# A change to a kernel

A Trainium2 kernel in Tile. Each change is traced through the code before it is run; then its result is given, and at the end why.

## The inputs

From the reference program:

~~~python
D_MODEL = 1024
BATCH = 1
SEQ = 256
DEPTH = 1
CONV_WIDTH = D_MODEL
CONV_K = 3
SSM_EXPAND = 2
D_INNER = SSM_EXPAND * D_MODEL
SSM_HEAD_DIM = 64
SSM_HEADS = D_INNER // SSM_HEAD_DIM
SSM_GROUPS = 4
SSM_STATE = 128
SSM_CONV_K = 4
SSM_CHUNK = 256
D_XBC = D_INNER + 2 * SSM_GROUPS * SSM_STATE
N_EXPERTS = 32
TOP_K = 4
D_FF = D_MODEL
SWIGLU_LIMIT = 7.0
SWIGLU_ALPHA = 1.702
MOE_BLOCK = 256
EPS = 1e-6
N_MOD = 6
IN_SIZES = (CONV_WIDTH, CONV_WIDTH, CONV_WIDTH, D_INNER, D_XBC, SSM_HEADS, D_MODEL, D_MODEL)
IN_SPLITS = tuple(int(s) for s in np.cumsum(IN_SIZES)[:-1])
D_IN_PROJ = int(sum(IN_SIZES))
kernel_name = 'hybrid_shortconv_ssd_moe_adaln'
_drawn_inputs = setup_inputs
def setup_inputs(seed: int = 0) -> dict:
    key = jax.random.key(seed)
    k = jax.random.split(key, 24)
    n = lambda kk, shape, s: jax.random.normal(kk, shape, jnp.float32) * s
    dt0 = jnp.exp(jax.random.uniform(k[8], (DEPTH, SSM_HEADS), jnp.float32,
                                     np.log(1e-3), np.log(1e-1)))
    return {
        'x': n(k[0], (BATCH, SEQ, D_MODEL), 1.0),
        'c': n(k[1], (BATCH, D_MODEL), 1.0),
        'w_ada': n(k[2], (DEPTH, D_MODEL, N_MOD * D_MODEL), 0.5 * D_MODEL ** -0.5),
        'b_ada': n(k[3], (DEPTH, N_MOD * D_MODEL), 0.02),
        'g_mix': 1.0 + n(k[4], (DEPTH, D_MODEL), 0.05),
        'w_in': n(k[5], (DEPTH, D_MODEL, D_IN_PROJ), D_MODEL ** -0.5),
        'w_sconv': n(k[6], (DEPTH, CONV_K, CONV_WIDTH), CONV_K ** -0.5),
        'w_sconv_out': n(k[7], (DEPTH, CONV_WIDTH, D_MODEL), CONV_WIDTH ** -0.5),
        'w_ssm_conv': n(k[9], (DEPTH, SSM_CONV_K, D_XBC), SSM_CONV_K ** -0.5),
        'b_ssm_conv': n(k[10], (DEPTH, D_XBC), 0.02),
        'dt_bias': dt0 + jnp.log(-jnp.expm1(-dt0)),
        'a_log': jnp.log(jax.random.uniform(k[11], (DEPTH, SSM_HEADS), jnp.float32, 1.0, 16.0)),
        'd_skip': 1.0 + n(k[12], (DEPTH, SSM_HEADS), 0.05),
        'g_ssm_norm': 1.0 + n(k[13], (DEPTH, D_INNER), 0.05),
        'w_ssm_out': n(k[14], (DEPTH, D_INNER, D_MODEL), D_INNER ** -0.5),
        'w_o': n(k[15], (DEPTH, D_MODEL, D_MODEL), D_MODEL ** -0.5),
        'g_ffn': 1.0 + n(k[16], (DEPTH, D_MODEL), 0.05),
        'w_router': n(k[17], (DEPTH, D_MODEL, N_EXPERTS), D_MODEL ** -0.5),
        'b_router': n(k[18], (DEPTH, N_EXPERTS), 0.01),
        'w_gu': n(k[19], (DEPTH, N_EXPERTS, D_MODEL, 2 * D_FF), D_MODEL ** -0.5),
        'b_gu': n(k[20], (DEPTH, N_EXPERTS, 2 * D_FF), 0.02),
        'w_down': n(k[21], (DEPTH, N_EXPERTS, D_FF, D_MODEL), D_FF ** -0.5),
        'b_down': n(k[22], (DEPTH, N_EXPERTS, D_MODEL), 0.02),
        'g_final': 1.0 + n(k[23], (D_MODEL,), 0.05),
    }
def setup_inputs(seed=0):
    import zlib
    import numpy as np
    out = dict(_drawn_inputs(seed))
    spreads = {}
    factors = {'b_ssm_conv': 8.0,
     'd_skip': 7.838,
     'g_ssm_norm': 4.299,
     'b_router': 14.235,
     'b_gu': 8.0,
     'b_down': 21.494}
    for name, (base, spread) in spreads.items():
        noise = np.random.default_rng([zlib.crc32(name.encode()), seed]).standard_normal(out[name].shape)
        drawn = base * np.exp(spread * noise) if base else spread * noise
        out[name] = __import__('jax').numpy.asarray(drawn.astype(out[name].dtype))
    for name, factor in factors.items():
        out[name] = (out[name] * factor).astype(out[name].dtype)
    return out
~~~

## The kernel

This version passes the check below. Parts that the changes do not touch are left out, as marked.

~~~python
from contextlib import ExitStack
import concourse.bass as bass
import concourse.tile as tile
from concourse import mybir
from concourse.masks import make_identity
from concourse._compat import with_exitstack
F32 = mybir.dt.float32
I32 = mybir.dt.int32
AF = mybir.ActivationFunctionType
ALU = mybir.AluOpType
PSUM = bass.MemoryType.PSUM
P = 128
D = 1024
T = 256
NE = 32
# ... lines 16 to 21 stand in the diff
    return bass.AP(tensor=ap_1d.tensor, offset=ap_1d.offset, ap=[[0, P], [1, n]])
@with_exitstack
def hybrid_block(ctx: ExitStack, tc: tile.TileContext, x, c, w_ada, b_ada, g_mix, w_main, w_dt,
                 w_gate, w_sconv, w_sconv_out, w_ssm_conv, b_ssm_conv, dt_bias, a_log, d_skip,
                 g_ssm_norm, w_ssm_out, w_o, g_ffn, w_router, b_router, w_gu, b_gu, w_down,
                 b_down, g_final, out):
    nc = tc.nc
    ctx.enter_context(tc.manual_schedule(engines=set(MANUAL)))
    def pool(name, bufs=1, side=None, space=None):
        kw = dict(name=name, bufs=bufs, reuse_waits="tile")
        if side is not None:
            kw["side"] = side
        if space is not None:
            kw["space"] = space
        return tc.tile_pool(**kw)
    const = ctx.enter_context(pool("const", side="left"))
    ring_a = ctx.enter_context(pool("ring_a", side="left"))
    slots = [(ring_a, f"ra{i}") for i in range(5)]
    ring_pos = [0]
    def grow_ring(new):
        i = ring_pos[0] % len(slots)
        slots[:] = new + slots[i:] + slots[:i]
        ring_pos[0] = 0
    def wtile(shape, nm):
        pl, tag = slots[ring_pos[0] % len(slots)]
        ring_pos[0] += 1
        return pl.tile(shape, F32, tag=tag, name=nm)
    def wload(shape, src, nm):
# ... lines 50 to 63 stand in the diff
    nc.gpsimd.iota(slot_id, pattern=[[1, T]], base=0, channel_multiplier=0,
                   allow_small_or_imprecise_dtypes=True)
    eps_c = const.tile([P, 1], F32, name="eps_c")
    nc.gpsimd.memset(eps_c, EPS)
# ... lines 68 to 79 stand in the diff
        return ps.tile(list(shape), F32, tag="aux", name=nm, bufs=2)
    def ptr(nm, shape):
        return ps.tile(list(shape), F32, tag="tr", name=nm, bufs=2)
    v1 = ssd.tile([96, P], F32, name="v1")
    v2 = ssd.tile([96, P], F32, name="v2")
    C0, BA0, GM0, SW0, CB0, GN0 = 0, 8, 24, 32, 56, 80
    nc.sync.dma_start(v1[C0:C0 + 8], c.rearrange("o (r p) -> (o r) p", p=P))
    nc.sync.dma_start(v1[BA0:BA0 + 16], b_ada[:, 0:2048].rearrange("o (r p) -> (o r) p", p=P))
    nc.sync.dma_start(v1[GM0:GM0 + 8], g_mix.rearrange("o (r p) -> (o r) p", p=P))
    xx = ssd.tile([P, 4, D], F32, tag="xst", name="xx")
    x_t, xn = xx[:, 0:2], xx[:, 2:4]
    for tb in range(2):
        nc.scalar.dma_start(x_t[:, tb], x[0, tb * P:(tb + 1) * P])
    nc.scalar.dma_start(v1[SW0:SW0 + 24], w_sconv[0].rearrange("t (r p) -> (t r) p", p=P))
    nc.scalar.dma_start(v1[CB0:CB0 + 24], b_ssm_conv.rearrange("o (r p) -> (o r) p", p=P))
    nc.scalar.dma_start(v1[GN0:GN0 + 16], g_ssm_norm.rearrange("o (r p) -> (o r) p", p=P))
    nc.scalar.dma_start(v2, w_ssm_conv[0].rearrange("t (r p) -> (t r) p", p=P))
    badar = keep.tile([P, 3, 512], F32, tag="vs", name="badar")
    for r in range(4):
        nc.scalar.dma_start(
# ... lines 100 to 108 stand in the diff
    wdt_t = ssd.tile([P, 8, NH], F32, name="wdt_t")
    nc.scalar.dma_start(wdt_t, w_dt)
    def load_ada(g):
        return [wload([P, 2, 2048],
                      w_ada[0, 256 * i:256 * i + 256, 2048 * g:2048 * g + 2048]
                      .rearrange("(k p) n -> p k n", p=P), f"wada{g}_{i}") for i in range(4)]
# ... lines 115 to 130 stand in the diff
    for tb in range(2):
        nc.vector.tensor_scalar(xn[:, tb], x_t[:, tb], rs[:, tb:tb + 1], None, op0=ALU.mult)
    def ada(g, w):
        pm = paux(f"pada{g}", [P, 512])
        for i in range(4):
            for k in range(2):
                kk = 2 * i + k
                for r in range(4):
                    nc.tensor.matmul(pm[32 * r:32 * r + 32],
                                     cond[:, kk:kk + 1].to_broadcast([P, 32]),
                                     w[i][:, k, 512 * r:512 * r + 512],
                                     start=(kk == 0), stop=(kk == 7))
        s = keep.tile([P, 512], F32, name=f"smod{g}")
        nc.vector.tensor_tensor(s, pm, badar[:, g], op=ALU.add)
        return s
    smod0 = ada(0, ada0)
# ... lines 147 to 156 stand in the diff
    for kp in range(4):
        xp = pmm(f"xp{kp}")
        for a in range(2):
            for tb in range(2):
                k = 2 * kp + a
                nc.tensor.transpose(xp[:, a, tb * P:tb * P + P], xn[:, tb, k * P:k * P + P], ident)
        for a in range(2):
            k = 2 * kp + a
            nc.scalar.activation(hT[:, k], xp[:, a], AF.Identity, bias=mflat[:, k:k + 1],
                                 scale=gsc[:, k:k + 1])
    def load_main(j, nm):
        return wload([P, 8, 512], w_main[j], nm)
    def proj(dst, w, c0, m=P):
        for k in range(8):
            nc.tensor.matmul(dst, w[:, k, c0:c0 + m], hT[:, k], start=(k == 0), stop=(k == 7))
    xs = ssd.tile([P, 16, T], F32, name="xs")
    bcx = ssd.tile([P, 8, T], F32, name="bcx")
    def conv_pair(w, c0, ch, dsts):
        pm = pmm(f"pc{ch}")
        for a in range(2):
            proj(pm[:, a], w, c0 + P * a)
        xb = tmp.tile([P, 2, T + 3], F32, name="xb")
        nc.gpsimd.memset(xb[:, :, 0:3], 0.0)
        nc.scalar.activation(xb[:, :, 3:], pm, AF.Copy)
        for a in range(2):
            t = tmp.tile([P, T], F32, name="cv")
            nc.vector.tensor_scalar(t, xb[:, a, 3:3 + T], v2t[:, 72 + ch + a:73 + ch + a], None,
                                    op0=ALU.mult)
            for j in range(3):
                col = 24 * j + ch + a
                nc.vector.scalar_tensor_tensor(t, xb[:, a, j:j + T], v2t[:, col:col + 1], t,
                                               op0=ALU.mult, op1=ALU.add)
            nc.scalar.activation(dsts[a], t, AF.Silu, bias=v1t[:, CB0 + ch + a:CB0 + ch + a + 1])
# ... lines 190 to 193 left out
            conv_pair(w, 256 * q, 16 + i, [bcx[:, i], bcx[:, i + 1]])
    pdt = paux("pdt", [NH, T])
    proj(pdt, wdt_t, 0, NH)
    dtx = ssd.tile([NH, T], F32, name="dtx")
    nc.vector.tensor_scalar(dtx, pdt, dtb, None, op0=ALU.add)
    dz = ssd.tile([NH, T], F32, name="dz")
    nc.vector.scalar_tensor_tensor(dz, dtx, -1.0, dtx, op0=ALU.mult, op1=ALU.min)
    nc.scalar.activation(dz, dz, AF.Exp)
    du = ssd.tile([NH, T], F32, name="du")
# ... lines 203 to 209 stand in the diff
    nc.vector.tensor_scalar(dc, du, -1.0, None, op0=ALU.add)
    nc.vector.tensor_tensor(dc, dz, dc, op=ALU.subtract)
    nc.vector.reciprocal(du, du)
    nc.vector.tensor_tensor(dc, dc, du, op=ALU.mult)
    nc.vector.tensor_tensor(dl, dl, dc, op=ALU.add)
    dtv = ssd.tile([NH, T], F32, name="dtv")
    nc.vector.scalar_tensor_tensor(dtv, dtx, 0.0, dl, op0=ALU.max, op1=ALU.add)
    nc.vector.tensor_scalar(dc, dtv, na, None, op0=ALU.mult)
    nc.vector.memset(dz, 1.0)
    acum = ssd.tile([NH, T], F32, name="acum")
    nc.vector.tensor_tensor_scan(acum, dz, dc, 0.0, op0=ALU.mult, op1=ALU.add)
    dac_p = ptr("dac_p", [P, 4, NH])
# ... lines 222 to 230 stand in the diff
        w = load_main(10 + j, f"wxs{j}")
        for q in range(2):
            i = 4 * j + 2 * q
            conv_pair(w, 256 * q, i, [xs[:, i], xs[:, i + 1]])
    smod1 = ada(1, load_ada(1))
    yz = keep.tile([P, 16, T], F32, name="yz")
    cbm = ssd.tile([P, 4, 384], F32, name="cbm")
    xst = ssd.tile([P, 2, 2048], F32, name="xst")
    def cb_group(g):
# ... lines 240 to 242 left out
        nc.vector.tensor_tensor(cbm[:, g, 0:P], pcb[:, 0:P], upper, op=ALU.mult)
        nc.vector.tensor_copy(cbm[:, g, P:256], pcb[:, P:256])
        nc.vector.tensor_tensor(cbm[:, g, 256:384], pcb[:, 256:384], upper, op=ALU.mult)
    def xs_tok(i):
        pt = ptr(f"xst{i}", [P, 2, 2, P])
        for a in range(2):
            for tb in range(2):
                nc.tensor.transpose(pt[:, tb, a], xs[:, i + a, tb * P:tb * P + P], ident)
        nc.scalar.activation(xst[:, :, P * i:P * i + 256], pt.rearrange("p t a c -> p t (a c)"),
                             AF.Copy)
# ... lines 253 to 264 left out
    def ssd_scores(hp):
        g = hp // 4
        pa = paux(f"pa{hp}", [P, 2, T])
        for a in range(2):
            h = 2 * hp + a
            nc.tensor.matmul(pa[:, a], ident[:NH, h:h + 1].to_broadcast([NH, P]), acum,
                             start=True, stop=True)
        sg = tmp.tile([P, 2, 384], F32, name="sg")
        for a in range(2):
            h = 2 * hp + a
            nc.vector.tensor_scalar(sg[:, a, 0:256], pa[:, a], dac[:, 0, h:h + 1], 0.0,
                                    op0=ALU.subtract, op1=ALU.min)
            nc.vector.tensor_scalar(sg[:, a, 256:384], pa[:, a, P:T], dac[:, 1, h:h + 1], 0.0,
                                    op0=ALU.subtract, op1=ALU.min)
        nc.scalar.activation(sg, sg, AF.Exp)
        for a in range(2):
            h = 2 * hp + a
            nc.vector.scalar_tensor_tensor(sg[:, a, 0:256], sg[:, a, 0:256], dac[:, 2, h:h + 1],
                                           cbm[:, g, 0:256], op0=ALU.mult, op1=ALU.mult)
            nc.vector.scalar_tensor_tensor(sg[:, a, 256:384], sg[:, a, 256:384],
                                           dac[:, 3, h:h + 1], cbm[:, g, 256:384],
                                           op0=ALU.mult, op1=ALU.mult)
        scores[hp] = sg
    sqs = {}
    def ssd_y(hp):
        g = hp // 4
        sg = scores.pop(hp)
        py = paux(f"py{hp}", [P, T])
        for a in range(2):
            ch = P * hp + 64 * a
            nc.tensor.matmul(py[64 * a:64 * a + 64, :], xst[:, 0, ch:ch + 64], sg[:, a, 0:256],
                             start=True, stop=False)
        for a in range(2):
            ch = P * hp + 64 * a
            nc.tensor.matmul(py[64 * a:64 * a + 64, P:T], xst[:, 1, ch:ch + 64],
                             sg[:, a, 256:384], start=False, stop=True)
        yd = tmp.tile([P, T], F32, name="yd")
        nc.vector.scalar_tensor_tensor(yd, xs[:, hp], dsk[:, hp:hp + 1], py,
                                       op0=ALU.mult, op1=ALU.add)
        nc.vector.tensor_tensor(yz[:, hp], yd, yz[:, hp], op=ALU.mult)
        if hp % 4 == 0:
            sqs[g] = ssd.tile([P, 4, T], F32, tag="bcx", name="sq")
        nc.scalar.activation(sqs[g][:, hp % 4], yz[:, hp], AF.Square)
        if hp % 4 == 3:
            pn = paux(f"pn{g}", [P, T])
            for i in range(4):
                nc.tensor.matmul(pn, ones, sqs[g][:, i], start=(i == 0), stop=(i == 3))
            rg = tmp.tile([P, T], F32, name="rg")
            rsqrt_mean(rg, pn, 512)
            for i in range(4):
                ch = 4 * g + i
                nc.vector.scalar_tensor_tensor(yz[:, ch], yz[:, ch], v1t[:, GN0 + ch:GN0 + ch + 1],
                                               rg, op0=ALU.mult, op1=ALU.mult)
    vs = keep.tile([P, 8, T], F32, name="vs")
    wsb = wsx = wsc = None
    for ch in range(8):
# ... lines 321 to 329 left out
        sb = tmp.tile([P, T], F32, name="sb")
        nc.scalar.activation(sb, pm[:, 0], AF.Copy)
        ub = tmp.tile([P, T + 2], F32, name="ub")
        nc.gpsimd.memset(ub[:, 0:2], 0.0)
        nc.vector.tensor_tensor(ub[:, 2:], sb, pm[:, 1], op=ALU.mult)
        t = tmp.tile([P, T], F32, name="sct")
        nc.vector.tensor_scalar(t, ub[:, 2:2 + T], v1t[:, SW0 + 16 + ch:SW0 + 17 + ch], None,
                                op0=ALU.mult)
        for j in range(2):
            col = SW0 + 8 * j + ch
            nc.vector.scalar_tensor_tensor(t, ub[:, j:j + T], v1t[:, col:col + 1], t,
                                           op0=ALU.mult, op1=ALU.add)
# ... lines 342 to 346 left out
        nc.vector.tensor_tensor(vs[:, ch], t, pmc, op=ALU.mult)
        ssd_y(2 * ch)
    ssd_y(15)
    early.close()
    merge = ExitStack()
    mg = merge.enter_context(pool("mg", bufs=2, side="right"))
    ring_b = ctx.enter_context(pool("ring_b", side="left"))
    grow_ring([(ring_b, f"rb{i}") for i in range(2)])
    mT = mg.tile([P, 8, T], F32, name="mT", bufs=1)
    for cp in range(4):
# ... lines 357 to 359 left out
        for a in range(2):
            ch = 2 * cp + a
            cs = slice(P * a, P * a + P)
            pg = pmm(f"pg{ch}")
            for s in range(2):
                for k in range(8):
                    nc.tensor.matmul(pg[:, s], wg[:, k, s, cs], hT[:, k], start=(k == 0),
                                     stop=(k == 7))
            py = pmm(f"pyab{ch}")
            for k in range(8):
                nc.tensor.matmul(py[:, 0], wa[:, k, cs], vs[:, k], start=(k == 0), stop=(k == 7))
            for k in range(16):
                nc.tensor.matmul(py[:, 1], wb[:, k, cs], yz[:, k], start=(k == 0), stop=(k == 15))
            sg = mg.tile([P, 2, T], F32, name="sgm")
            nc.scalar.activation(sg, pg, AF.Sigmoid)
            nc.vector.tensor_tensor(sg, sg, py, op=ALU.mult)
            nc.vector.tensor_tensor(mT[:, ch], sg[:, 0], sg[:, 1], op=ALU.add)
    wo = [wload([P, 4, D], w_o[0, 512 * i:512 * i + 512].rearrange("(k p) n -> p k n", p=P),
                f"wo{i}") for i in range(2)]
    moe_c = ctx.enter_context(pool("moe_c", side="left"))
    bcs = keep.tile([P, 3, D], F32, tag="yz", name="bcs")
    gt2 = moe_c.tile([P, D], F32, name="gt2")
    nc.scalar.dma_start(bcs[:, 2], rows_bcast(g_ffn, D))
    for i, (sm, r) in enumerate(((smod1, 0), (smod1, 2), (smod2, 0), (smod2, 2))):
        for hh in range(2):
            pb = paux(f"pb{i}{hh}", [P, 512])
            col = 32 * (r + hh)
            nc.tensor.matmul(pb, ident[:, col:col + 1].to_broadcast([P, P]), sm, start=True,
                             stop=True)
            if i == 2:
                nc.vector.scalar_tensor_tensor(bcs[:, 2, 512 * hh:512 * hh + 512], pb, 1.0,
                                               bcs[:, 2, 512 * hh:512 * hh + 512], op0=ALU.add,
                                               op1=ALU.mult)
            else:
# ... lines 394 to 402 stand in the diff
    rs2 = const.tile([P, 2], F32, name="rs2")
    wr = mg.tile([P, 8, NE], F32, name="wr", bufs=1)
    nc.scalar.dma_start(wr, w_router[0].rearrange("(p k) e -> p k e", k=8))
    br = mg.tile([P, NE], F32, name="br", bufs=1)
    nc.scalar.dma_start(br, rows_bcast(b_router, NE))
    bgu = moe_c.tile([P, 512], F32, name="bgu")
    for q in range(4):
        nc.scalar.dma_start(bgu[32 * q:32 * q + 32], b_gu[0, :, 512 * q:512 * q + 512])
    lg = const.tile([P, 2, NE], F32, name="lg")
    mask = const.tile([P, 2, NE], F32, name="mask")
    wt = const.tile([P, 2, NE], F32, name="wt")
    posm = const.tile([P, 2, NE], F32, name="posm")
    m8 = const.tile([P, 2, 8], F32, name="m8")
    nmx = const.tile([P, 2], F32, name="nmx")
    sm = const.tile([P, 2], F32, name="sm")
    for tb in range(2):
        for hh in range(2):
            po = pmm(f"po{tb}{hh}", (P, 512))
            for k in range(8):
                nc.tensor.matmul(po, mT[:, k, tb * P:tb * P + P],
                                 wo[k // 4][:, k % 4, 512 * hh:512 * hh + 512],
                                 start=(k == 0), stop=(k == 7))
# ... lines 425 to 435 stand in the diff
                                bcs[:, 1].rearrange("t (p k) -> t p k", k=8), op=ALU.add)
        for kq in range(2):
            pt = ptr(f"h2T{tb}{kq}", [P, 4, P])
            for k in range(4):
                nc.tensor.transpose(pt[:, k], h2[:, tb, 4 * kq + k], ident)
            nc.scalar.activation(h2T[:, 4 * kq:4 * kq + 4, tb], pt, AF.Copy)
        pl = paux(f"pl{tb}", [P, NE])
        for k in range(8):
            nc.tensor.matmul(pl, h2T[:, k, tb], wr[:, k], start=(k == 0), stop=(k == 7))
        nc.vector.tensor_tensor(lg[:, tb], pl, br, op=ALU.add)
        nc.vector.max(m8[:, tb], lg[:, tb])
        nc.vector.tensor_scalar(nmx[:, tb:tb + 1], m8[:, tb, 0:1], -1.0, None, op0=ALU.mult)
# ... lines 448 to 450 left out
        nc.scalar.activation(wt[:, tb], lg[:, tb], AF.Exp, bias=nmx[:, tb:tb + 1])
        nc.vector.scalar_tensor_tensor(wt[:, tb], wt[:, tb], 1.0, mask[:, tb], op0=ALU.mult,
                                       op1=ALU.mult, accum_out=sm[:, tb:tb + 1])
        nc.vector.reciprocal(sm[:, tb:tb + 1], sm[:, tb:tb + 1])
        nc.vector.tensor_scalar(wt[:, tb], wt[:, tb], sm[:, tb:tb + 1], None, op0=ALU.mult)
    pp = paux("pp", [P, 3, NE])
    nc.tensor.matmul(pp[:, 0], strict, mask[:, 0], start=True, stop=True)
    nc.tensor.matmul(pp[:, 1], strict, mask[:, 1], start=True, stop=False)
    nc.tensor.matmul(pp[:, 1], ones, mask[:, 0], start=False, stop=True)
    nc.tensor.matmul(pp[:, 2], ones, mask[:, 0], start=True, stop=False)
# ... lines 461 to 489 stand in the diff
        g = [wload([P, 2, 2048], gu[:, 2 * i:2 * i + 2], f"wgu{e}_{i}") for i in range(4)]
# ... lines 491 to 513 stand in the diff
            for i, e in enumerate((a, b)):
# ... lines 515 to 528 stand in the diff
            hh = q % 2
            nc.tensor.matmul(pgu[q // 2][64 * hh:64 * hh + 64],
                             ident[:, 32 * q + e:32 * q + e + 1].to_broadcast([P, CAP]), bgu,
                             start=True, stop=False)
        for k in range(8):
            for q in range(4):
                hh = q % 2
# ... lines 536 to 549 stand in the diff
        for q in range(4):
            nc.tensor.transpose(pt[:, q], u[:, q:512:4], ident)
        aT = moe.tile([P, 4, P], F32, name="aT")
        nc.scalar.activation(aT, pt, AF.Copy)
        for h in range(2):
            for q in range(4):
                for dh in range(2):
                    cg = cgs[dh]
# ... lines 558 to 634 stand in the diff
_OUTS = [((1, 256, 1024), 'float32')]
def _layout(inputs):
    import numpy as _np
    a = {k: _np.asarray(v) for k, v in inputs.items()}
    w_in = a.pop('w_in')[0].reshape(8, 128, 10272)
    a['w_main'] = w_in[:, :, :8192].reshape(8, 128, 16, 512).transpose(2, 1, 0, 3)
    a['w_dt'] = w_in[:, :, 8192:8224].transpose(1, 0, 2)
    a['w_gate'] = w_in[:, :, 8224:].reshape(8, 128, 2, 4, 256).transpose(3, 1, 0, 2, 4)
# ... lines 643 to 646 left out
def kernel(**inputs):
# ... lines 648 to 654 left out
    for name, a in _layout(inputs).items():
        arrays[f"in_{name}_dram"] = a
        args.append(nc.dram_tensor(f"in_{name}_dram", a.shape, _mybir.dt.from_np(a.dtype), kind="ExternalInput").ap())
    for i, (shape, dtype) in enumerate(_OUTS):
        dt = _mybir.dt.from_np(_np.dtype(dtype))
        args.append(nc.dram_tensor(f"out_{i}_dram", shape, dt, kind="ExternalOutput").ap())
# ... lines 661 to 665 left out
~~~

## The check

Each version is built for the chip and then run in the instruction-level simulator with its race detector on. The run must end, and the outputs must be finite and agree with the reference within bounds. A version can fail by a data race, a semaphore race, a deadlock, NaN or inf, wrong values, a read of memory that it has not written, or a refusal by the build. The simulator fills memory that was never written with NaN and refuses most reads of bytes that still belong to an earlier tile. Tile gives a tile its slot at its first write; tiles of one tag take their slots in the order in which the code first writes them, while other ready work may be reordered; a deadlock over slots is found when the kernel is built.

## Change 1, to the kernel above

~~~diff
--- before.py
+++ after.py
@@ -16,6 +16,8 @@
 NH = 32
 EPS = 1e-6
 CAP = 64
+XCAP = 32
+LIMIT = 7.0
 IF_ENGINES = (mybir.EngineType.PE, mybir.EngineType.Activation, mybir.EngineType.DVE)
 MANUAL = IF_ENGINES + (mybir.EngineType.Pool,)
 def rows_bcast(ap_1d, n):
@@ -50,14 +52,20 @@
         t = wtile(shape, nm)
         nc.sync.dma_start(t, src)
         return t
+    mixer = ExitStack()
+    keep = mixer.enter_context(pool("keep", side="right"))
+    ps = mixer.enter_context(pool("ps", space=PSUM))
+    early = ExitStack()
+    ssd = early.enter_context(pool("ssd", side="left"))
+    tmp = early.enter_context(pool("tmp", bufs=2, side="left"))
     ident = const.tile([P, P], F32, name="ident")
     make_identity(nc, ident)
-    ones = const.tile([P, P], F32, name="ones")
+    ones = keep.tile([P, P], F32, name="ones")
     nc.gpsimd.memset(ones, 1.0)
-    upper = const.tile([P, P], F32, name="upper")
+    upper = keep.tile([P, P], F32, name="upper")
     nc.gpsimd.affine_select(out=upper, in_=ones, pattern=[[1, P]], compare_op=ALU.is_ge, fill=0.0,
                             base=0, channel_multiplier=-1)
-    strict = const.tile([P, P], F32, name="strict")
+    strict = keep.tile([P, P], F32, name="strict")
     nc.gpsimd.affine_select(out=strict, in_=ones, pattern=[[1, P]], compare_op=ALU.is_gt, fill=0.0,
                             base=0, channel_multiplier=-1)
     slot_id = const.tile([P, T], F32, name="slot_id")
@@ -68,12 +76,6 @@
     def rsqrt_mean(dst, src, n):
         nc.scalar.activation(dst, src, AF.Ln, bias=eps_c, scale=1.0 / n)
         nc.scalar.activation(dst, dst, AF.Exp, bias=0.0, scale=-0.5)
-    mixer = ExitStack()
-    keep = mixer.enter_context(pool("keep", side="right"))
-    ps = mixer.enter_context(pool("ps", space=PSUM))
-    early = ExitStack()
-    ssd = early.enter_context(pool("ssd", side="left"))
-    tmp = early.enter_context(pool("tmp", bufs=2, side="left"))
     def pmm(nm, shape=(P, 2, T)):
         return ps.tile(list(shape), F32, tag="mm", name=nm, bufs=4)
     def paux(nm, shape):
@@ -100,9 +102,9 @@
             badar[32 * r:32 * r + 32],
             bass.AP(tensor=b_ada.tensor, offset=b_ada.offset + 512 * r,
                     ap=[[0, 32], [2048, 3], [1, 512]]))
-    dtb = const.tile([NH, 1], F32, name="dtb")
+    dtb = keep.tile([NH, 1], F32, name="dtb")
     nc.scalar.dma_start(dtb, dt_bias.rearrange("o h -> h o"))
-    alog = const.tile([NH, 1], F32, name="alog")
+    alog = keep.tile([NH, 1], F32, name="alog")
     nc.scalar.dma_start(alog, a_log.rearrange("o h -> h o"))
     dsk_r = ssd.tile([P, NH], F32, name="dsk_r")
     nc.scalar.dma_start(dsk_r, rows_bcast(d_skip, NH))
@@ -115,16 +117,16 @@
     ada0 = load_ada(0)
     v1p = ptr("v1p", [P, 96])
     nc.tensor.transpose(v1p, v1, ident[:96, :96])
-    v1t = const.tile([P, 96], F32, name="v1t")
+    v1t = keep.tile([P, 96], F32, name="v1t")
     nc.vector.tensor_copy(v1t, v1p)
     v2p = ptr("v2p", [P, 96])
     nc.tensor.transpose(v2p, v2, ident[:96, :96])
-    v2t = const.tile([P, 96], F32, name="v2t")
+    v2t = keep.tile([P, 96], F32, name="v2t")
     nc.vector.tensor_copy(v2t, v2p)
-    cond = const.tile([P, 8], F32, name="cond")
+    cond = keep.tile([P, 8], F32, name="cond")
     nc.scalar.activation(cond, v1t[:, C0:C0 + 8], AF.Silu)
-    xss = const.tile([P, 2], F32, name="xss")
-    rs = const.tile([P, 2], F32, name="rs")
+    xss = keep.tile([P, 2], F32, name="xss")
+    rs = keep.tile([P, 2], F32, name="rs")
     for tb in range(2):
         nc.scalar.activation(xn[:, tb], x_t[:, tb], AF.Square, accum_out=xss[:, tb:tb + 1])
     rsqrt_mean(rs, xss, D)
@@ -147,10 +149,10 @@
     mcol_p = ptr("mcol_p", [P, 4, P])
     for q in range(4):
         nc.tensor.transpose(mcol_p[:, q], smod0[:, P * q:P * q + P], ident)
-    mcol = const.tile([P, 4, 4], F32, name="mcol")
+    mcol = keep.tile([P, 4, 4], F32, name="mcol")
     nc.vector.tensor_copy(mcol.rearrange("p r q -> p q r"), mcol_p[:, :, 0:P:32])
     mflat = mcol.rearrange("p r q -> p (r q)")
-    gsc = const.tile([P, 8], F32, name="gsc")
+    gsc = keep.tile([P, 8], F32, name="gsc")
     nc.vector.scalar_tensor_tensor(gsc, mflat[:, 8:16], 1.0, v1t[:, GM0:GM0 + 8],
                                    op0=ALU.add, op1=ALU.mult)
     hT = keep.tile([P, 8, T], F32, name="hT")
@@ -203,7 +205,7 @@
     nc.vector.tensor_scalar(du, dz, 1.0, None, op0=ALU.add)
     dl = ssd.tile([NH, T], F32, name="dl")
     nc.scalar.activation(dl, du, AF.Ln)
-    na = const.tile([NH, 1], F32, name="na")
+    na = keep.tile([NH, 1], F32, name="na")
     nc.scalar.activation(na, alog, AF.Exp)
     nc.vector.tensor_scalar(na, na, -1.0, None, op0=ALU.mult)
     dc = ssd.tile([NH, T], F32, name="dc")
@@ -222,9 +224,9 @@
     for tb in range(2):
         nc.tensor.transpose(dac_p[:, tb], acum[:, tb * P:tb * P + P], ident[:NH, :NH])
         nc.tensor.transpose(dac_p[:, 2 + tb], dtv[:, tb * P:tb * P + P], ident[:NH, :NH])
-    dac = const.tile([P, 4, NH], F32, name="dac")
+    dac = keep.tile([P, 4, NH], F32, name="dac")
     nc.vector.tensor_copy(dac, dac_p)
-    dsk = const.tile([P, 16], F32, name="dsk")
+    dsk = keep.tile([P, 16], F32, name="dsk")
     nc.vector.tensor_copy(dsk[0:64], dsk_r[0:64, 0:NH:2])
     nc.vector.tensor_copy(dsk[64:128], dsk_r[64:128, 1:NH:2])
     for j in range(4):
@@ -394,9 +396,9 @@
                 dst = gt2[:, 512 * hh:512 * hh + 512] if i == 3 else \
                     bcs[:, i, 512 * hh:512 * hh + 512]
                 nc.scalar.activation(dst, pb, AF.Copy)
-    x2 = moe_c.tile([P, 2, D], F32, name="x2")
+    o_acc = moe_c.tile([P, 2, D], F32, name="o_acc")
     for tb in range(2):
-        nc.scalar.dma_start(x2[:, tb], x[0, tb * P:(tb + 1) * P])
+        nc.scalar.dma_start(o_acc[:, tb], x[0, tb * P:(tb + 1) * P])
     h2 = moe_c.tile([P, 2, 8, P], F32, name="h2")
     h2T = keep.tile([P, 8, 2, P], F32, tag="hT", name="h2T")
     ss2 = const.tile([P, 2], F32, name="ss2")
@@ -425,11 +427,11 @@
             sl = slice(512 * hh, 512 * hh + 512)
             t = mg.tile([P, 512], F32, name="t2")
             nc.vector.tensor_tensor(t, po, bcs[:, 0, sl], op=ALU.mult)
-            nc.vector.tensor_tensor(x2[:, tb, sl], x2[:, tb, sl], t, op=ALU.add)
+            nc.vector.tensor_tensor(o_acc[:, tb, sl], o_acc[:, tb, sl], t, op=ALU.add)
         t = keep.tile([P, D], F32, tag="vs", name="t3")
-        nc.scalar.activation(t, x2[:, tb], AF.Square, accum_out=ss2[:, tb:tb + 1])
+        nc.scalar.activation(t, o_acc[:, tb], AF.Square, accum_out=ss2[:, tb:tb + 1])
         rsqrt_mean(rs2[:, tb:tb + 1], ss2[:, tb:tb + 1], D)
-        nc.vector.scalar_tensor_tensor(t, x2[:, tb], rs2[:, tb:tb + 1], bcs[:, 2],
+        nc.vector.scalar_tensor_tensor(t, o_acc[:, tb], rs2[:, tb:tb + 1], bcs[:, 2],
                                        op0=ALU.mult, op1=ALU.mult)
         nc.vector.tensor_tensor(h2[:, tb].rearrange("t k p -> t p k"),
                                 t.rearrange("t (p k) -> t p k", k=8),
@@ -461,29 +463,36 @@
     nc.tensor.matmul(pp[:, 2], ones, mask[:, 1], start=False, stop=True)
     cnt = const.tile([P, NE], I32, name="cnt")
     nc.vector.tensor_copy(cnt, pp[:, 2])
+    cmax = const.tile([P, 1], F32, name="cmax")
+    nc.vector.tensor_reduce(cmax, pp[:, 2], axis=mybir.AxisListType.X, op=ALU.max)
+    cnt_max = const.tile([P, 1], I32, name="cnt_max")
+    nc.vector.tensor_copy(cnt_max, cmax)
     for tb in range(2):
         nc.vector.scalar_tensor_tensor(posm[:, tb], pp[:, tb], 1000.0, mask[:, tb], op0=ALU.add,
                                        op1=ALU.mult)
     nc.vector.tensor_scalar(posm, posm, -1000.0, None, op0=ALU.add)
     merge.close()
     mixer.close()
-    moe = ctx.enter_context(pool("moe", bufs=2, side="right"))
+    moe = ctx.enter_context(pool("moe", side="right"))
     ps2 = ctx.enter_context(pool("ps2", bufs=2, space=PSUM))
-    o_acc = moe.tile([P, 2, D], F32, name="o_acc", bufs=1)
-    bd = moe.tile([NE, D], F32, tag="ysb", name="bd")
-    nc.scalar.dma_start(bd, b_down[0])
-    wtT_p = ps2.tile([NE, 2, P], F32, tag="tr", name="wtT_p")
-    for tb in range(2):
-        nc.tensor.transpose(wtT_p[:, tb], wt[:, tb], ident)
-    wtT = const.tile([NE, 2, P], F32, name="wtT")
-    nc.vector.tensor_copy(wtT, wtT_p)
-    for tb in range(2):
-        for hh in range(2):
-            pb = ps2.tile([P, 512], F32, tag="gc", name=f"pbd{tb}{hh}")
-            nc.tensor.matmul(pb, wtT[:, tb], bd[:, 512 * hh:512 * hh + 512], start=True, stop=True)
-            nc.scalar.activation(o_acc[:, tb, 512 * hh:512 * hh + 512], pb, AF.Copy)
     ring_c = ctx.enter_context(pool("ring_c", side="left"))
-    grow_ring([(ring_c, "rc0")])
+    grow_ring([(ring_c, f"rc{i}") for i in range(3)])
+    def add_b_down():
+        bd = moe.tile([NE, D], F32, tag="ysb", name="bd")
+        nc.scalar.dma_start(bd, b_down[0])
+        wtT_p = ps2.tile([NE, 2, P], F32, tag="tr", name="wtT_p")
+        for tb in range(2):
+            nc.tensor.transpose(wtT_p[:, tb], wt[:, tb], ident)
+        wtT = moe.tile([NE, 2, P], F32, tag="aT", name="wtT")
+        nc.vector.tensor_copy(wtT, wtT_p)
+        for tb in range(2):
+            for hh in range(2):
+                sl = slice(512 * hh, 512 * hh + 512)
+                pb = ps2.tile([P, 512], F32, tag="gc", name=f"pbd{tb}{hh}")
+                nc.tensor.matmul(pb, wtT[:, tb], bd[:, sl], start=True, stop=True)
+                t = moe.tile([P, 512], F32, tag="u", name=f"bdt{tb}{hh}")
+                nc.vector.tensor_tensor(t, pb, gt2[:, sl], op=ALU.mult)
+                nc.vector.tensor_tensor(o_acc[:, tb, sl], o_acc[:, tb, sl], t, op=ALU.add)
     def load_expert(e):
         gu = w_gu[0, e].rearrange("(p k) n -> p k n", k=8)
         dn = w_down[0, e].rearrange("(h p q) n -> h p q n", h=2, q=4)
@@ -491,23 +500,23 @@
         d = [wload([P, 4, D], dn[h], f"wdn{e}_{h}") for h in range(2)]
         return g, d
     def one_hot(dst, e, tb, base, weights):
+        n = dst.shape[-1]
         if weights:
-            nc.vector.tensor_scalar(dst, slot_id[:, base:base + CAP], posm[:, tb, e:e + 1],
+            nc.vector.tensor_scalar(dst, slot_id[:, base:base + n], posm[:, tb, e:e + 1],
                                     wt[:, tb, e:e + 1], op0=ALU.is_equal, op1=ALU.mult)
         else:
-            nc.vector.tensor_scalar(dst, slot_id[:, base:base + CAP], posm[:, tb, e:e + 1], None,
+            nc.vector.tensor_scalar(dst, slot_id[:, base:base + n], posm[:, tb, e:e + 1], None,
                                     op0=ALU.is_equal)
-    def gather(pt, n, nm):
-        xg = moe.tile([P, 8, n], F32, tag="xg", name=f"xg{nm}")
-        for kq in range(2):
-            pg = ps2.tile([P, 4, n], F32, tag="gc", name=f"pgat{nm}{kq}")
-            for k in range(4):
+    def gather(xg, sel, n, nm):
+        step = min(8, 512 // n)
+        for k0 in range(0, 8, step):
+            pg = ps2.tile([P, step, n], F32, tag="gc", name=f"pgat{nm}{k0}")
+            for k in range(step):
                 for tb in range(2):
-                    nc.tensor.matmul(pg[:, k], h2[:, tb, 4 * kq + k], pt[:, tb, 0:n],
-                                     start=(tb == 0), stop=(tb == 1))
-            nc.scalar.activation(xg[:, 4 * kq:4 * kq + 4], pg, AF.Copy)
-        return xg
-    def prep(a, b):
+                    nc.tensor.matmul(pg[:, k], h2[:, tb, k0 + k], sel[:, tb], start=(tb == 0),
+                                     stop=(tb == 1))
+            nc.scalar.activation(xg[:, k0:k0 + step], pg, AF.Copy)
+    def select(a, b):
         sel = moe.tile([P, 2, 2 * CAP], F32, name="sel")
         pw = moe.tile([P, 2, 3 * CAP], F32, name="pw")
         for tb in range(2):
@@ -515,14 +524,23 @@
                 one_hot(sel[:, tb, CAP * i:CAP * i + CAP], e, tb, 0, False)
             for i, e in enumerate((a, b, a)):
                 one_hot(pw[:, tb, CAP * i:CAP * i + CAP], e, tb, 0, True)
-        xg = gather(sel, 2 * CAP, f"{a}")
+        return sel, pw
+    def prep(a, sel, pw):
+        xg = moe.tile([P, 8, 2 * CAP], F32, name="xg")
+        gather(xg, sel, 2 * CAP, f"{a}")
         pt = ps2.tile([P, 2, 2, P], F32, tag="tr", name=f"ppw{a}")
         for s in range(2):
             for tb in range(2):
                 nc.tensor.transpose(pt[:, s, tb], pw[:, tb, CAP * s:CAP * s + 2 * CAP], ident)
-        pwT = moe.tile([P, 2, 2, P], F32, name="pwT")
+        pwT = moe.tile([P, 2, 2, P], F32, name="pwT", bufs=2)
         nc.vector.tensor_copy(pwT, pt)
         return xg, pwT
+    def swiglu(pg, pu, g, u):
+        nc.vector.tensor_scalar(g, pg, LIMIT, None, op0=ALU.min)
+        nc.scalar.activation(pg, g, AF.Sigmoid, scale=1.702)
+        nc.vector.tensor_scalar(u, pu, LIMIT, -LIMIT, op0=ALU.min, op1=ALU.max)
+        nc.vector.scalar_tensor_tensor(u, u, 1.0, g, op0=ALU.add, op1=ALU.mult)
+        nc.vector.tensor_tensor(u, u, pg, op=ALU.mult)
     def gate_up(e, w, xg, s0):
         pgu = [ps2.tile([P, 512], F32, tag=f"gu{i}", name=f"pgu{e}{i}", bufs=1) for i in range(2)]
         for q in range(4):
@@ -536,14 +554,11 @@
                 nc.tensor.matmul(pgu[q // 2][64 * hh:64 * hh + 64], xg[:, k, s0:s0 + CAP],
                                  w[k // 2][:, k % 2, 512 * q:512 * q + 512],
                                  start=False, stop=(k == 7))
+        return pgu
+    def act(pgu):
         g = moe.tile([P, 512], F32, name="g")
-        nc.vector.tensor_scalar(g, pgu[0], 7.0, None, op0=ALU.min)
-        sgm = moe.tile([P, 512], F32, name="sgm2")
-        nc.scalar.activation(sgm, g, AF.Sigmoid, scale=1.702)
         u = moe.tile([P, 512], F32, name="u")
-        nc.vector.tensor_scalar(u, pgu[1], 7.0, -7.0, op0=ALU.min, op1=ALU.max)
-        nc.vector.scalar_tensor_tensor(u, u, 1.0, g, op0=ALU.add, op1=ALU.mult)
-        nc.vector.tensor_tensor(u, u, sgm, op=ALU.mult)
+        swiglu(pgu[0], pgu[1], g, u)
         return u
     def down(e, w, u, outs, cgs):
         pt = ps2.tile([P, 4, P], F32, tag="tr", name=f"pact{e}")
@@ -558,77 +573,166 @@
                     nc.tensor.matmul(outs[dh][64 * cg:64 * cg + 64], aT[:, q, 64 * h:64 * h + 64],
                                      w[h][:, q, 512 * dh:512 * dh + 512],
                                      start=(h == 0 and q == 0), stop=(h == 1 and q == 3))
-    def combine(pwT, ysb):
+    def add_out(lhs, rhs, nm):
         for tb in range(2):
             for dh in range(2):
-                pc = ps2.tile([P, 512], F32, tag="gc", name=f"pcomb{tb}{dh}")
-                nc.tensor.matmul(pc, pwT[:, dh, tb], ysb[:, dh], start=True, stop=True)
+                pc = ps2.tile([P, 512], F32, tag="gc", name=f"pc{nm}{tb}{dh}")
+                nc.tensor.matmul(pc, lhs(tb, dh), rhs(dh), start=True, stop=True)
                 sl = slice(512 * dh, 512 * dh + 512)
                 nc.vector.tensor_tensor(o_acc[:, tb, sl], o_acc[:, tb, sl], pc, op=ALU.add)
-    def extra(e, w, base):
-        sel = moe.tile([P, 2, CAP], F32, tag="sel", name=f"selx{e}")
-        pw = moe.tile([P, 2, 2 * CAP], F32, tag="pw", name=f"pwx{e}")
+    def combine(pwT, ysb):
+        add_out(lambda tb, dh: pwT[:, dh, tb], lambda dh: ysb[:, dh], "m")
+    def extra_gate_up(e, w, ux):
+        sel = moe.tile([P, 2, XCAP], F32, tag="selx", name=f"selx{e}")
         for tb in range(2):
-            one_hot(sel[:, tb], e, tb, base, False)
-            for i in range(2):
-                one_hot(pw[:, tb, CAP * i:CAP * i + CAP], e, tb, base, True)
-        xg = gather(sel, CAP, f"x{e}")
-        u = gate_up(e, w[0], xg, 0)
+            one_hot(sel[:, tb], e, tb, CAP, False)
+        xg = moe.tile([P, 8, XCAP], F32, tag="aT", name=f"xgx{e}")
+        gather(xg, sel, XCAP, f"x{e}")
+        pgx = [ps2.tile([P, 512], F32, tag="gc", name=f"pgx{e}{i}") for i in range(2)]
+        for k in range(-1, 8):
+            for q in range(4):
+                dst = pgx[q // 2][32 * q:32 * q + 32]
+                if k < 0:
+                    nc.tensor.matmul(dst, ident[:, 32 * q + e:32 * q + e + 1]
+                                     .to_broadcast([P, XCAP]), bgu, start=True, stop=False,
+                                     tile_position=(0, 32 * q))
+                else:
+                    nc.tensor.matmul(dst, xg[:, k],
+                                     w[k // 2][:, k % 2, 512 * q:512 * q + 512],
+                                     start=False, stop=(k == 7), tile_position=(0, 32 * q))
+        g = moe.tile([64, 512], F32, tag="g", name=f"gx{e}")
+        swiglu(pgx[0][0:64], pgx[1][64:128], g, ux)
+    def extra_down(e, w, ux):
+        pt = ps2.tile([P, 4, 64], F32, tag="tr", name=f"pactx{e}")
+        for q in range(4):
+            nc.tensor.transpose(pt[:, q], ux[:, q:512:4], ident[:64, :64])
+        aT = moe.tile([P, 4, 64], F32, tag="aT", name=f"aTx{e}")
+        nc.scalar.activation(aT, pt, AF.Copy)
         py = ps2.tile([P, 512], F32, tag="gc", name=f"pyx{e}")
-        down(e, w[1], u, [py, py], (0, 1))
+        for q in range(4):
+            for h in range(2):
+                for dh in range(2):
+                    r = 64 * h + 32 * dh
+                    nc.tensor.matmul(py[r:r + 32], aT[:, q, 32 * h:32 * h + 32],
+                                     w[h][:, q, 512 * dh:512 * dh + 512],
+                                     start=(q == 0), stop=(q == 3), tile_position=(0, r))
         ysb = moe.tile([P, 512], F32, tag="g", name=f"yx{e}")
-        nc.vector.tensor_copy(ysb, py)
-        pt = ps2.tile([P, 2, P], F32, tag="tr", name=f"ppwx{e}")
-        for tb in range(2):
-            nc.tensor.transpose(pt[:, tb], pw[:, tb], ident)
-        pwT = moe.tile([P, 2, P], F32, tag="sgm2", name=f"pwTx{e}")
-        nc.vector.tensor_copy(pwT, pt)
+        for r in range(4):
+            sl = slice(32 * r, 32 * r + 32)
+            nc.vector.tensor_tensor(ysb[sl], py[sl], gt2[sl, 512 * (r % 2):512 * (r % 2) + 512],
+                                    op=ALU.mult)
+        pw = moe.tile([P, 2, 2, 2, 2, XCAP], F32, tag="u", name=f"pwx{e}")
+        nc.gpsimd.memset(pw, 0.0)
         for tb in range(2):
             for dh in range(2):
-                pc = ps2.tile([P, 512], F32, tag="gc", name=f"pcx{e}{tb}{dh}")
-                nc.tensor.matmul(pc, pwT[64 * dh:64 * dh + 64, tb], ysb[64 * dh:64 * dh + 64],
-                                 start=True, stop=True)
-                sl = slice(512 * dh, 512 * dh + 512)
-                nc.vector.tensor_tensor(o_acc[:, tb, sl], o_acc[:, tb, sl], pc, op=ALU.add)
-    def overflow(e, w):
+                for h in range(2):
+                    one_hot(pw[:, tb, dh, h, dh], e, tb, CAP, True)
+        pp_ = ps2.tile([P, 2, 2, P], F32, tag="tr", name=f"ppwx{e}")
+        for tb in range(2):
+            for dh in range(2):
+                nc.tensor.transpose(pp_[:, tb, dh], pw[:, tb, dh].rearrange("t h d s -> t (h d s)"),
+                                    ident)
+        pwT = moe.tile([P, 2, 2, P], F32, tag="aT", name=f"pwTx{e}")
+        nc.vector.tensor_copy(pwT, pp_)
+        add_out(lambda tb, dh: pwT[:, tb, dh], lambda dh: ysb, f"x{e}")
+    def expert(e, xg, s0, fill, py, cgs):
+        w = load_expert(e)
         rv = nc.values_load(cnt[0:1, e:e + 1], engines=IF_ENGINES, min_val=0, max_val=T)
-        for j in range(1, T // CAP):
-            with tc.If(rv > j * CAP):
-                extra(e, w, j * CAP)
-    nxt = prep(0, 1)
-    prev = None
+        pgu = gate_up(e, w[0], xg, s0)
+        u = act(pgu)
+        ux = moe.tile([64, 512], F32, name="ux")
+        with tc.If(rv > CAP):
+            extra_gate_up(e, w[0], ux)
+        fill()
+        down(e, w[1], u, py, cgs)
+        with tc.If(rv > CAP):
+            extra_down(e, w[1], ux)
+    def leftover():
+        for e in range(NE):
+            w = load_expert(e)
+            for base in (CAP + XCAP, CAP + XCAP + P):
+                n = min(P, T - base)
+                sel = moe.tile([P, 2, n], F32, tag="sel", name=f"sell{e}")
+                pw = moe.tile([P, 2, n], F32, tag="pw", name=f"pwl{e}")
+                for tb in range(2):
+                    one_hot(sel[:, tb], e, tb, base, False)
+                    one_hot(pw[:, tb], e, tb, base, True)
+                xg = moe.tile([P, 8, n], F32, tag="xg", name=f"xgl{e}")
+                gather(xg, sel, n, f"l{e}")
+                pt = ps2.tile([n, 2, P], F32, tag="tr", name=f"ppwl{e}")
+                for tb in range(2):
+                    nc.tensor.transpose(pt[:, tb], pw[:, tb], ident)
+                pwT = moe.tile([n, 2, P], F32, tag="pwT", name=f"pwTl{e}", bufs=2)
+                nc.vector.tensor_copy(pwT, pt)
+                py = [ps2.tile([n, 512], F32, tag=f"y{i}", name=f"pyl{e}{i}", bufs=1)
+                      for i in range(2)]
+                for h in range(2):
+                    pgu = [ps2.tile([n, 512], F32, tag=f"gu{i}", name=f"pgul{e}{i}", bufs=1)
+                           for i in range(2)]
+                    for i in range(2):
+                        q = 2 * i + h
+                        nc.tensor.matmul(pgu[i], ident[:, 32 * q + e:32 * q + e + 1]
+                                         .to_broadcast([P, n]), bgu, start=True, stop=False)
+                        for k in range(8):
+                            nc.tensor.matmul(pgu[i], xg[:, k],
+                                             w[0][k // 2][:, k % 2, 512 * q:512 * q + 512],
+                                             start=False, stop=(k == 7))
+                    g = moe.tile([n, 512], F32, tag="g", name=f"gl{e}")
+                    u = moe.tile([n, 512], F32, tag="u", name=f"ul{e}")
+                    swiglu(pgu[0], pgu[1], g, u)
+                    pa = ps2.tile([P, 4, n], F32, tag="tr", name=f"pactl{e}")
+                    for q in range(4):
+                        nc.tensor.transpose(pa[:, q], u[:, q:512:4], ident[:n, :n])
+                    aT = moe.tile([P, 4, n], F32, tag="aT", name=f"aTl{e}")
+                    nc.scalar.activation(aT, pa, AF.Copy)
+                    for q in range(4):
+                        for dh in range(2):
+                            nc.tensor.matmul(py[dh], aT[:, q],
+                                             w[1][h][:, q, 512 * dh:512 * dh + 512],
+                                             start=(h == 0 and q == 0), stop=(h == 1 and q == 3))
+                ysb = moe.tile([n, 2, 512], F32, tag="ysb", name=f"yl{e}")
+                for dh in range(2):
+                    nc.vector.tensor_tensor(ysb[:, dh], py[dh], gt2[:n, 512 * dh:512 * dh + 512],
+                                            op=ALU.mult)
+                add_out(lambda tb, dh: pwT[:, tb], lambda dh: ysb[:, dh], f"l{e}")
+    nxt = prep(0, *select(0, 1))
+    state = {}
     for pr in range(NE // 2):
         a, b = 2 * pr, 2 * pr + 1
         xg, pwT = nxt
-        wa_ = load_expert(a)
-        ua = gate_up(a, wa_[0], xg, 0)
-        if prev is not None:
-            combine(*prev)
         py = [ps2.tile([P, 512], F32, tag=f"y{i}", name=f"py{pr}{i}", bufs=1) for i in range(2)]
-        down(a, wa_[1], ua, py, (0, 1))
-        overflow(a, wa_)
-        wb_ = load_expert(b)
-        ub_ = gate_up(b, wb_[0], xg, CAP)
-        if pr + 1 < NE // 2:
-            nxt = prep(b + 1, b + 2)
-        down(b, wb_[1], ub_, py, (1, 0))
+        def fill_a():
+            if pr > 0:
+                combine(*state["prev"])
+            else:
+                add_b_down()
+            if pr + 1 < NE // 2:
+                state["sel"] = select(b + 1, b + 2)
+        def fill_b():
+            if pr + 1 < NE // 2:
+                state["nxt"] = prep(b + 1, *state["sel"])
+        expert(a, xg, 0, fill_a, py, (0, 1))
+        expert(b, xg, CAP, fill_b, py, (1, 0))
         ysb = moe.tile([P, 2, 512], F32, name="ysb")
-        nc.scalar.activation(ysb[:, 0], py[0], AF.Copy)
-        nc.vector.tensor_copy(ysb[:, 1], py[1])
-        overflow(b, wb_)
-        prev = (pwT, ysb)
-    combine(*prev)
+        for dh in range(2):
+            nc.vector.tensor_tensor(ysb[:, dh], py[dh], gt2[:, 512 * dh:512 * dh + 512],
+                                    op=ALU.mult)
+        nxt = state.get("nxt")
+        state["prev"] = (pwT, ysb)
+    combine(*state["prev"])
+    most = nc.values_load(cnt_max[0:1, 0:1], min_val=0, max_val=T)
+    with tc.If(most > CAP + XCAP):
+        leftover()
     gfin = moe.tile([P, D], F32, tag="ysb", name="gfin")
     nc.scalar.dma_start(gfin, rows_bcast(g_final, D))
     fs = const.tile([P, 2], F32, name="fs")
     for tb in range(2):
-        nc.vector.tensor_tensor(o_acc[:, tb], o_acc[:, tb], gt2, op=ALU.mult)
-        nc.vector.tensor_tensor(x2[:, tb], x2[:, tb], o_acc[:, tb], op=ALU.add)
-        nc.scalar.activation(o_acc[:, tb], x2[:, tb], AF.Square, accum_out=fs[:, tb:tb + 1])
+        sq = moe.tile([P, D], F32, tag="xg", name="fsq")
+        nc.scalar.activation(sq, o_acc[:, tb], AF.Square, accum_out=fs[:, tb:tb + 1])
         rsqrt_mean(fs[:, tb:tb + 1], fs[:, tb:tb + 1], D)
-        nc.vector.scalar_tensor_tensor(x2[:, tb], x2[:, tb], fs[:, tb:tb + 1], gfin,
+        nc.vector.scalar_tensor_tensor(o_acc[:, tb], o_acc[:, tb], fs[:, tb:tb + 1], gfin,
                                        op0=ALU.mult, op1=ALU.mult)
-        nc.sync.dma_start(out[0, tb * P:(tb + 1) * P], x2[:, tb])
+        nc.sync.dma_start(out[0, tb * P:(tb + 1) * P], o_acc[:, tb])
 _INS = ['x', 'c', 'w_ada', 'b_ada', 'g_mix', 'w_main', 'w_dt', 'w_gate', 'w_sconv', 'w_sconv_out',
         'w_ssm_conv', 'b_ssm_conv', 'dt_bias', 'a_log', 'd_skip', 'g_ssm_norm', 'w_ssm_out', 'w_o',
         'g_ffn', 'w_router', 'b_router', 'w_gu', 'b_gu', 'w_down', 'b_down', 'g_final']
~~~

### Trace

1. The diff in order.
- Constants: `XCAP = 32`, `LIMIT = 7.0`.
- Pools `keep`, `ps`, `ssd` and `tmp` open earlier. `ones`, `upper`, `strict`, `v1t`, `v2t`, `cond`, `xss`, `rs`, `mcol`, `gsc`, `na`, `dac`, `dsk`, `dtb` and `alog` move from `const` to `keep`.
- `x2` becomes `o_acc` in `moe_c`, preloaded with x.
- New `cmax` and `cnt_max` (a reduce from PSUM, then a cast).
- Pool `moe` goes from bufs=2 to bufs=1. `ring_c` has 3 slots. The b_down term moves into `add_b_down`, with tags ysb, aT, u, tr, gc.
- `gather`, `select`, `prep` and `swiglu` are reshaped. The sigmoid is now written to PSUM.
- `extra_gate_up` and `extra_down` use 32-wide column tiles. `expert` calls `fill()` between `act` and `down`. `leftover` sits under an If.
- The pair loop and the tail use `state`, `gt2` scaling and `fsq` in tag xg.

2. Moved constants: is any read after `mixer.close()`? After the close, the code reads these earlier tiles: `ident`, `slot_id`, `eps_c`, `posm`, `wt`, `cnt`, `cnt_max`, `gt2`, `bgu`, `h2` and `o_acc`, all in `const` or `moe_c`. `strict` and `ones` are last used in the `pp` matmuls, before the close. Nothing reaches back into `keep`.

3. Space in the last phase, per partition. The rings hold 5+2+3 slots of 16384, which is 163840. `moe_c` is gt2 4096 + o_acc 8192 + h2 8192 + bgu 2048 = 22528. The printed `const` tiles, padded to 32 B, are ident 512, slot_id 1024, eps_c/ss2/rs2 96, lg/mask/wt/posm 1024, m8 64, nmx/sm 64, cnt 128, cmax/cnt_max/fs 96, together 3008. `moe` is sel 1024, pw 1536, xg 4096, pwT 2×2048, g, u, ux and aT 2048 each, ysb 4096, selx 256, together 23296. The total is 212672. The Trainium skill's SBUF page gives about 208 KiB usable, that is 212992. It fits, with very little left, as far as the printed tiles show.

4. PSUM: gc 2, tr 2, gu0, gu1, y0 and y1 make 8 banks. The `leftover` tiles reuse these tags, each at most 2 KiB.

5. `extra_gate_up`: are the quadrants and bits right? For q=0..3, dst is `pgx[q // 2][32q:32q+32]`. Gate lands on partitions 0-63 of bank 0 and up on 64-127 of bank 1. Each q is one quadrant, starting with `start=True` at k=-1. The Trainium skill's PSUM page says that such a start clears only the bank × written quadrants, so the neighbour's partial sum survives. `swiglu(pgx[0][0:64], pgx[1][64:128], ...)` reads exactly the written rows. Each VectorE instruction has at most one PSUM tensor input: `u, u, pg` has one. The sigmoid goes to PSUM as fp32, which ScalarE may write.

6. `extra_down`: r = 64h + 32dh covers 0, 32, 64, 96, each over q=0..3 with its own start. The scaling loop uses r%2 = dh. `pw[:, tb, dh, h, dh]` flattened as (h d s) gives row 64h+32dh+s, matching `py`, and the memset supplies zeros elsewhere. The values agree.

7. Coverage of slots: 0-63 in the main path, 64-95 in extra, then `leftover` bases 96 (n=128) and 224 (n=32). That ends at 256, all T positions.

8. Now bufs=1. Which tiles stay live across `fill()`? In `expert`:
`u = act(pgu)`, then the If, then `fill()`, then `down(e, w[1], u, py, cgs)`.
In `act`, `u = moe.tile([P, 512], F32, name="u")` takes the default tag u, as `bcs` with `tag="yz"` shares the slot of `yz` elsewhere. Its slot is the only one of that tag. `down` reads it in `nc.tensor.transpose(pt[:, q], u[:, q:512:4], ident)`, so its last reader comes after `fill()`.

9. First trip, pr=0, expert 0: `fill_a` takes the else arm and calls `add_b_down()`. There `t = moe.tile([P, 512], F32, tag="u", name=f"bdt{tb}{hh}")` is first written by `nc.vector.tensor_tensor(t, pb, gt2[:, sl], op=ALU.mult)`. That write needs the slot of `u`, which is released only after the four transposes in `down`. Could those transposes run first?

10. `ctx.enter_context(tc.manual_schedule(engines=set(MANUAL)))` names PE, Activation, DVE and Pool, so PE follows the code order: wtT_p transposes, pbd00, pbd01, pbd10, pbd11, then `down`. `pb` has tag gc with bufs=2. pbd00 and pbd01 take the two banks. pbd10 needs pbd00 released, and its reader is the DVE multiply into the first `t`. That multiply waits for `u`, whose reader on PE stands behind pbd10. The cycle is: DVE bdt00 → PE down transposes → PE pbd10 → DVE bdt00. Nothing runtime-dependent enters it; the overflow If blocks only come before and after.

11. Do other tags cross `fill` in the same way? `wtT` in aT is finished before `down` allocates aT. `bd` in ysb is finished before the pair's `ysb`. Later, `combine` reads the previous `ysb` before a new one exists. `select` in `fill_a` replaces sel and pw, whose readers in the previous `prep` are done. `prep` in `fill_b` rewrites xg after `gate_up(b)` has read it, and pwT has two slots. For pr=7 and pr=15, `fill_a` calls `combine`, which allocates no u. Only the pr=0 call collides.

12. Ring: each expert has 6 loads. All 10 slots exist by then, and on PE the readers of the tile that holds a ring slot all come in code order ahead of the readers of the load that takes that slot next, so this does not close a second cycle.

13. Weighing: numerics, banks and space hold as printed, though space is very tight. The slot cycle on tag u at the first expert is certain on every schedule with the engines in code order, and the build's slot allocation should meet it before any simulation. The forecast is a deadlock over slots.

Verdict before the run: it deadlocks (chance of passing: 4 in 100).

### Result

The version deadlocked.

~~~text
DeadlockException: Deadlock detected!
Tile wgu2_2_2836 (needed by I-2837, InstDMACopy from kernel.py::53) is waiting for a slot of tag 'rb1' of pool 'ring_b' (bufs=1); all of that tag's slots are held by wdn0_0_2330.
Tile wgu2_3_2838 (needed by I-2839, InstDMACopy from kernel.py::53) is waiting for a slot of tag 'ra3' of pool 'ring_a' (bufs=1); all of that tag's slots are held by wdn0_1_2332.
Tile wdn2_0_2840 (needed by I-2841, InstDMACopy from kernel.py::53) is waiting for a slot of tag 'ra4' of pool 'ring_a' (bufs=1); all of that tag's slots are held by wgu1_0_2580.
Tile wdn2_1_2842 (needed by I-2843, InstDMACopy from kernel.py::53) is waiting for a slot of tag 'ra0' of pool 'ring_a' (bufs=1); all of that tag's slots are held by wgu1_1_2582.
Tile wgu3_0_3075 (needed by I-3076, InstDMACopy from kernel.py::53) is waiting for a slot of tag 'ra1' of pool 'ring_a' (bufs=1); all of that tag's slots are held by wgu1_2_2584.
Tile wgu3_1_3077 (needed by I-3078, InstDMACopy from kernel.py::53) is waiting for a slot of tag 'ra2' of pool 'ring_a' (bufs=1); all of that tag's slots are held by wgu1_3_2586.
Tile bdt00_2468 (needed by I-2469, InstTensorTensor from kernel.py::494) is waiting for a slot of tag 'u' of pool 'moe' (bufs=1); all of that tag's slots are held by u_2385.
Tile pbd10_2476 (needed by I-2477, InstMatmult from kernel.py::492) is waiting for a slot of tag 'gc' of pool 'ps2' (bufs=2); all of that tag's slots are held by pbd00_2466, pbd01_2471.
Tile wgu3_2_3079 (needed by I-3080, InstDMACopy from kernel.py::53) is waiting for a slot of tag 'rc0' of pool 'ring_c' (bufs=1); all of that tag's slots are held by wdn1_0_2588.
Tile wgu3_3_3081 (needed by I-3082, InstDMACopy from kernel.py::53) is waiting for a slot of tag 'rc1' of pool 'ring_c' (bufs=1); all of that tag's slots are held by wdn1_1_2590.
[cut]
~~~

## Trying a fix

Steps 9 and 10 found it: bdt00_2468 waits for u_2385, and pbd10_2476 for pbd00_2466. Tag g is free before fill(), so bdt takes it. Precaution: pwx's memset moves from Pool to DVE, because rv is loaded for IF_ENGINES only. The message is cut.

~~~diff
--- before.py
+++ after.py
@@ -491,5 +491,5 @@
                 pb = ps2.tile([P, 512], F32, tag="gc", name=f"pbd{tb}{hh}")
                 nc.tensor.matmul(pb, wtT[:, tb], bd[:, sl], start=True, stop=True)
-                t = moe.tile([P, 512], F32, tag="u", name=f"bdt{tb}{hh}")
+                t = moe.tile([P, 512], F32, tag="g", name=f"bdt{tb}{hh}")
                 nc.vector.tensor_tensor(t, pb, gt2[:, sl], op=ALU.mult)
                 nc.vector.tensor_tensor(o_acc[:, tb, sl], o_acc[:, tb, sl], t, op=ALU.add)
@@ -623,5 +623,5 @@
                                     op=ALU.mult)
         pw = moe.tile([P, 2, 2, 2, 2, XCAP], F32, tag="u", name=f"pwx{e}")
-        nc.gpsimd.memset(pw, 0.0)
+        nc.vector.memset(pw, 0.0)
         for tb in range(2):
             for dh in range(2):
~~~

The readers of g, and of gx in the If, all come before add_b_down, so bdt00 no longer waits for transposes in down, and pbd00 can be released. The tile keeps its 2048 bytes, so the space total is unchanged. The memset stays ahead of one_hot on DVE. What remains is a fault hidden by the deadlock: the very tight margin, ux written and read in two Ifs, or leftover. A pass is likelier than not. Chance of passing: 73 in 100.

The patched version passed the check.

The pass confirms that `bdt` in tag `g` cures the fault, with the slot total and the filler work kept; the patched version was not run on a chip. The memset on VectorE was never tested alone, so its need is not proven; it gives up the Pool placement. Calling `add_b_down` before the pair loop would also remove the wait, at the price of its place between `act` and `down`.

## Why change 1 failed

The deciding rule, from the code and the settled behaviour of Tile, is that a one-slot tag cannot be taken again before the held tile's last reader has run. The build therefore deadlocks if that reader is queued behind work that itself waits for the new tile's first write. Before the change, the b_down term was copied from `pb` straight into `o_acc` ahead of the expert loop, with no tile of tag `u` there.

On a chip. The build stops while the instructions are being ordered, so no program exists and nothing reaches a chip.

The trace in hindsight. The forecast of a deadlock was right, and steps 8 to 10 decided it. The recount of step 3 agrees, though it limits itself to printed tiles. Step 10 rests on `manual_schedule` keeping TensorE in code order, which the result supports. Step 12 holds: the ring waits listed in the message were knock-on effects, and the patched version builds with the ring unchanged. Its pass also agrees with the values of steps 5 to 7 as far as the check's inputs reach them; the run does not show whether any expert's count entered the overflow blocks or `leftover`.

To carry over. When a change cuts a tag's slots or moves work between a tile's producer and its last reader, list every tag that work allocates. Where the slot it needs is held by a tile whose last reader comes later, check that this reader is not queued behind work that itself waits for the new tile.
